# A change to a kernel

A Trainium2 kernel in raw Bass. Each change is traced through the code before it is run; then its result is given, and at the end why.

## The inputs

From the reference program:

~~~python
D_MODEL = 1024
BATCH = 1
SEQ = 512
DEPTH = 2
N_META = 16
EPS = 1e-6
ROPE_THETA = 10000.0
Q_BLOCK = 128
N_BRANCHES = 3
POOL_WINDOWS = (2, 4, 8, 16)
N_POOL_GROUPS = 4
C_A = D_MODEL
POOL_GROUP_DIM = C_A // N_POOL_GROUPS
RWKV_HEAD_DIM = 64
C_B = D_MODEL
RWKV_HEADS = C_B // RWKV_HEAD_DIM
RWKV_DECAY_RANK = 64
RWKV_A_RANK = 64
RWKV_GATE_RANK = 128
RWKV_VRES_RANK = 32
RWKV_GN_EPS = 64e-5
DSA_HEADS = 16
DSA_NOPE_DIM = 64
DSA_ROPE_DIM = 32
DSA_V_DIM = 64
C_C = DSA_HEADS * DSA_V_DIM
DSA_Q_RANK = 256
DSA_KV_RANK = 128
IDX_HEADS = 8
IDX_DIM = 64
IDX_ROPE_DIM = 32
MAX_TOPK = 256
N_GROUPS = 4
EXPERTS_PER_GROUP = 4
N_EXPERTS = N_GROUPS * EXPERTS_PER_GROUP
EXPERT_TOPK = 2
EXPERT_HIDDEN = 256
C_SHIFT = 3 * C_B + RWKV_DECAY_RANK + RWKV_A_RANK + RWKV_GATE_RANK
C_DSA_IN = DSA_Q_RANK + DSA_KV_RANK + DSA_ROPE_DIM + IDX_DIM + IDX_HEADS
C_IN = N_BRANCHES * D_MODEL + C_A + C_SHIFT + C_DSA_IN
kernel_name = 'hybrid_pool_rwkv7_dsa_hiermoe'
~~~

The reference program's inputs, by name, type and shape:

~~~text
x: float32 [1, 512, 1024]
meta_tokens: float32 [16, 1024]
norm_mix: float32 [2, 1024]
w_in: float32 [2, 1024, 7912]
mu_shift: float32 [2, 3328]
pool_w: float32 [2, 4, 256, 256]
pool_scale: float32 [2, 1024]
rwkv_w0: float32 [2, 1024]
rwkv_w2: float32 [2, 64, 1024]
rwkv_a0: float32 [2, 1024]
rwkv_a2: float32 [2, 64, 1024]
rwkv_g2: float32 [2, 128, 1024]
rwkv_k_k: float32 [2, 1024]
rwkv_k_a: float32 [2, 1024]
rwkv_r_k: float32 [2, 16, 64]
rwkv_ln_w: float32 [2, 1024]
rwkv_ln_b: float32 [2, 1024]
vres_w_down: float32 [1, 1024, 32]
vres_mu: float32 [1, 32]
vres_v0: float32 [1, 1024]
vres_v2: float32 [1, 32, 1024]
mla_q_norm: float32 [2, 256]
mla_kv_norm: float32 [2, 128]
mla_w_uq: float32 [2, 256, 1536]
mla_w_uk: float32 [2, 16, 128, 64]
mla_w_uv: float32 [2, 16, 128, 64]
idx_w_q: float32 [2, 256, 512]
idx_k_norm_w: float32 [2, 64]
idx_k_norm_b: float32 [2, 64]
w_proj_a: float32 [2, 1024, 1024]
w_proj_b: float32 [2, 1024, 1024]
w_proj_c: float32 [2, 1024, 1024]
w_out: float32 [2, 1024, 1024]
norm_ffn: float32 [2, 1024]
router_w_group: float32 [2, 1024, 4]
router_b_group: float32 [2, 4]
router_w_expert: float32 [2, 1024, 16]
router_b_expert: float32 [2, 16]
expert_w1: float32 [2, 16, 1024, 256]
expert_w3: float32 [2, 16, 1024, 256]
expert_w2: float32 [2, 16, 256, 1024]
norm_final: float32 [1024]
~~~

## The kernel

This version passes the check below. Parts that the changes do not touch are left out, as marked.

~~~python
import numpy as np
import concourse.bass as bass
from concourse import mybir
from contextlib import ExitStack
D, SEQ, N_META, DEPTH = 1024, 512, 16, 2
T = SEQ + N_META
P = 128
KD = D // P
HALF = T // 2
CH = 96
NCH = -(-T // CH)
TP = NCH * CH
RT = T // NCH
NPAIR = 8
RING = 4
EPS = 1e-6
GN_EPS = 64e-5
TOPK = min(256, SEQ // 4)
LEVELS = [2, 4, 8, 16, 32, 64]
# ... lines 20 to 25 stand in the diff
FIRST, _n = {}, 0
for _k, _v in ROUNDS.items():
# ... lines 28 to 31 left out
for _k, _v in (("ident", 128), ("ones", 128), ("headones", 128), ("perm", 128), ("cos", T), ("sin", T),
               ("reset", T), ("grams", 4 * CH), ("low1", CH), ("level", (1 + len(LEVELS)) * CH), ("causal", CH),
# ... lines 34 to 50 left out
class Steps:
    def __init__(self, sem, names):
        self.sem, self.names, self.next = sem, list(names), 0
        self.place = {n: i for i, n in enumerate(self.names)}
    def inc(self, name):
        assert self.names[self.next] == name, (self.names[self.next], name)
        self.next = (self.next + 1) % len(self.names)
        return self.sem
    def at(self, turn, name):
        return (turn + 1) * len(self.names) + self.place[name] + 1
    def before(self, turn, name):
        return turn * len(self.names) + self.place[name] + 1
def trunk_program(nc, x_t, consts, params, stream, out_t):
# ... lines 64 to 69 left out
    with ctx:
        def sb(name, shape):
            return ctx.enter_context(nc.sbuf_tensor(name, shape, f32))
        def sem(name):
            return ctx.enter_context(nc.semaphore(name))
# ... lines 75 to 79 left out
        ring = sb("ring", [P, RING, KD * P])
# ... lines 81 to 83 left out
        ps = ctx.enter_context(nc.psum_tensor("ps", [P, 8, 512], f32))
# ... lines 85 to 87 left out
        ident, ones, headones, perm, cos, sin = map(c, ("ident", "ones", "headones", "perm", "cos", "sin"))
        def pc(name, j=0, rows=P):
            o, n = PARAMS[name]
            return par[0:rows, ds(o + j, 1)] if not isinstance(j, int) else par[0:rows, o + j:o + j + 1]
# ... lines 92 to 104 left out
        def acc(bank, rows=slice(0, P)):
            return ps[rows, bank:bank + 2, 0:HALF]
        def two(ap):
            return ap.rearrange("p (a b) -> p a b", a=2)
# ... lines 109 to 114 left out
        passed = {k: sem(f"{k}_passed") for k in ("PE", "DVE", "Activation", "Pool")}
        def alone(eng):
            eng.sem_inc(passed[eng.engine.name], 1)
        phase_of = {"pe": 0, "dve": 0, "act": 0, "pool": 0}
        def next_phase(eng, me, layer):
# ... lines 120 to 126 left out
            alone(eng)
        norm_pe = Steps(sem("norm_pe"), ["sum"])
        norm_act = Steps(sem("norm_act"), ["sq0", "sq1", "sq2", "sq3", "sq4", "sq5", "sq6", "sq7", "sqrt"])
        norm_dve = Steps(sem("norm_dve"), ["mean"])
# ... lines 131 to 151 stand in the diff
        pool_pe = Steps(sem("pool_pe"), [f"p{j}" for j in range(8)] + [f"y{j}" for j in range(8)])
        pool_act = Steps(sem("pool_act"), [f"p{j}" for j in range(8)] + [f"y{j}" for j in range(8)])
        pool_dve = Steps(sem("pool_dve"), [f"p{j}" for j in range(8)])
        lat_pe = Steps(sem("lat_pe"), ["cq0", "cq1", "ckv", "kidx", "kr", "qsum", "kvsum", "mean", "var", "kperm",
                                       "rperm", "q0", "q1", "q2", "q3", "qp0", "qp1", "qp2", "qp3", "w"])
        lat_act = Steps(sem("lat_act"), ["cq0", "cq1", "ckv", "kidx", "kr", "sq", "std", "var", "std2",
                                         "q0", "q1", "q2", "q3", "w"])
        lat_dve = Steps(sem("lat_dve"), ["means", "latents", "center", "var", "kidx", "ropes", "rope0", "rope1",
# ... lines 160 to 200 left out
        lr_wa, lr_g, lr_v = t(T), t(T), t(T)
        raw_r, raw_k, raw_v = t(T + 1), t(T + 1), t(T + 1)
        pr, pk, pv = t(T), t(T), t(TP)
        tz, ta, tv, pg, pg_now = t(T), t(T), t(T), t(T), t(T)
        sqk, cum, kk, kh, bonus = t(T), t(T), t(T), t(T), t(T)
        G, Gi, Gx, vfb = t(T), t(T), t(T), t(T)
        ar = t(2, TP)
        bb, kb_ = t(TP), t(TP)
        arh = t(4, TP)
# ... lines 210 to 213 left out
        half_w0, half_a0, half_v0 = t(8), t(8), t(8)
# ... lines 215 to 217 left out
        inv_t = area_m(2 * NCH, CH, rows=CH)
        inv = area_m(2 * NCH, CH, rows=CH)
        lv_a = area_m(2 * NCH, CH, rows=CH)
        lv_as = [lv_a[:, 4 * x:4 * x + 4, :] for x in range(3)]
        lv_ts = [lv_t[:, 4 * x:4 * x + 4, :] for x in range(3)]
# ... lines 223 to 272 left out
        def _(pe):
            mm = nc.tensor.matmul
# ... lines 275 to 289 left out
            def let_go():
                pe.drain().then_inc(w_free[used.pop()], 1)
# ... lines 292 to 299 left out
            def halves(lhsT, rhs, bank, rows=slice(0, P), start=True, stop=True):
                for hf in range(2):
                    last = mm(ps[rows, bank + hf, 0:HALF], lhsT, rhs[:, hf * HALF:(hf + 1) * HALF],
                              start=start, stop=stop)
                return last
            def norm(turn, n=KD):
                for j in range(n):
                    pe.wait_ge(norm_act.sem, norm_act.at(turn, f"sq{j}"))
# ... lines 308 to 310 left out
            with pe.Fori(0, DEPTH) as l:
# ... lines 312 to 317 left out
                project(2, rnd, u, 4, low_pe.inc("vres"))
                release(3, rnd)
                next_phase(pe, "pe", l)
                def prepare(turn, rnd, first, last):
# ... lines 322 to 329 stand in the diff
                                pe.wait_ge(A.sem, A.at(turn, free))
                            halves(ring[rw, 0, n * P:(n + 1) * P], src[rw, :], b).then_inc(prep_pe.inc(name), 1)
                            if n == 3:
# ... lines 333 to 344 stand in the diff
                        if kb == 7:
                            mm_.then_inc(prep_pe.inc(name), 1)
# ... lines 347 to 353 stand in the diff
                    def act_did(name):
                        pe.wait_ge(A.sem, A.at(it, name))
# ... lines 356 to 374 stand in the diff
                            mm(ps[0:CH, b + hd, 0:2 * CH], bb[:, cc], a_r, start=True, stop=True)
# ... lines 376 to 408 stand in the diff
                        dve_did(f"nm{LEVELS[-1]}_2" if i == 0 else f"s{i - 1}")
                        mm(ps[0:CH, 0, 0:P], ar[:, 0, cc], state, start=True, stop=False, skip_group_check=True)
                        for hd in range(2):
# ... lines 412 to 424 stand in the diff
                        tr = tile_rows(i)
                        c2 = slice(i * CH, i * CH + tr)
                        mm(ps[:, 2, 0:tr], state, ar[:, 1, c2], start=True, stop=False, skip_group_check=True)
                        for hd in range(2):
                            rw = slice(64 * hd, 64 * hd + 64)
                            mm(ps[rw, 2, 0:tr], us[0:CH, rw], gr[:, 2 * i + hd, CH:CH + tr],
                               start=False, stop=False, skip_group_check=True)
                            last = mm(ps[rw, 2, 0:tr], tmv[:, rw], gr[:, 2 * i + hd, 3 * CH:3 * CH + tr],
                                      start=False, stop=True, skip_group_check=True)
                        last.then_inc(S.inc(f"o{i}"), 1)
                        if i < NCH - 1:
# ... lines 436 to 453 stand in the diff
                pair(NPAIR - 1, False)
                next_phase(pe, "pe", l)
                def merge(phase, k):
                    with pe.Fori(0, 4) as q:
                        it, rnd = l * 12 + 4 * k + q, rnd0 + FIRST[phase] + q
                        for n in range(2):
                            pe.wait_ge(merge_dve.sem, merge_dve.before(it, f"m{n}"))
# ... lines 461 to 488 left out
                def act_did(name):
                    pe.wait_ge(A.sem, A.at(l, name))
                def dve_did(name):
                    pe.wait_ge(V.sem, V.at(l, name))
# ... lines 493 to 533 left out
                for n, (i, hd) in enumerate(IDX):
# ... lines 535 to 539 left out
                    rw = slice(64 * (hd % 2), 64 * (hd % 2) + 64)
# ... lines 541 to 547 left out
                with pe.Fori(0, 2) as q:
                    it, rnd = l * 2 + q, rnd0 + FIRST["heads"] + q
                    S, A, V = att_pe, att_act, att_dve
                    def act_did(name):
                        pe.wait_ge(A.sem, A.at(it, name))
                    def dve_did(name):
                        pe.wait_ge(V.sem, V.at(it, name))
                    for hd in range(8):
# ... lines 556 to 582 left out
                        for step in range(NCH + 2):
# ... lines 584 to 605 left out
                            if step >= 2:
                                i = step - 2
                                act_did(f"pt{i}_{hd}")
                                rw = slice(64 * z, 64 * z + 64)
# ... lines 610 to 664 left out
        def _(act):
# ... lines 666 to 670 left out
            def norm(turn):
                for j in range(KD):
                    A_(n_sq[:, j, :], h[:, j, :], ACT.Square).then_inc(norm_act.inc(f"sq{j}"), 1)
                act.wait_ge(norm_dve.sem, norm_dve.at(turn, "mean"))
                A_(n_rs, n_rs, ACT.Sqrt).then_inc(norm_act.inc("sqrt"), 1)
            with act.Fori(0, DEPTH) as l:
# ... lines 677 to 679 left out
                for name, dst, b in (("wa", raw_r, 0), ("g", raw_k, 2), ("vres", raw_v, 4)):
                    act.wait_ge(low_pe.sem, low_pe.at(l, name))
                    A_(two(dst[:, 1:]), acc(b), ACT.Copy).then_inc(low_act.inc(name), 1)
                act.wait_ge(low_dve.sem, low_dve.at(l, "shift"))
                A_(lr_wa[0:64, :], lr_wa[0:64, :], ACT.Tanh)
                A_(lr_g, lr_g, ACT.Tanh, scale=0.5).then_inc(low_act.inc("tanh"), 1)
                next_phase(act, "act", l)
                def evacuate(turn, q, *names):
# ... lines 688 to 702 stand in the diff
                    A_(G, cum, ACT.Exp)
                    A_(Gi, cum, ACT.Exp, scale=-1.0)
                    A_(Gx, Gx, ACT.Exp).then_inc(prep_act.inc("G"), 1)
                def key_squares(turn):
                    act.wait_ge(prep_dve.sem, prep_dve.at(turn, "kk"))
                    A_(sqk, kk, ACT.Square).then_inc(prep_act.inc("sq"), 1)
# ... lines 709 to 730 stand in the diff
                            pe_did(f"d{i - 1}")
                        A_(us[0:CH, :], ps[0:CH, 1, 0:P], ACT.Copy).then_inc(S.inc(f"u{i}"), 1)
# ... lines 733 to 758 stand in the diff
                next_phase(act, "act", l)
                def merge(k):
                    with act.Fori(0, 4) as q:
                        it = l * 12 + 4 * k + q
                        for n in range(2):
                            act.wait_ge(merge_dve.sem, merge_dve.before(it, f"m{n}"))
                            act.wait_ge(merge_pe.sem, merge_pe.at(it, f"g{n}"))
                            A_(two(g_tanh[:, n, :]), acc(4 * n + 2), ACT.Tanh, scale=0.5
# ... lines 767 to 769 left out
                for j in range(8):
# ... lines 771 to 773 left out
                    A_(two(p_raw[:, j % 2, :]), acc(2 * (j % 4)), ACT.Copy).then_inc(pool_act.inc(f"p{j}"), 1)
# ... lines 775 to 780 left out
                def pe_did(name):
                    act.wait_ge(lat_pe.sem, lat_pe.at(l, name))
                def dve_did(name):
                    act.wait_ge(lat_dve.sem, lat_dve.at(l, name))
# ... lines 785 to 818 left out
                with act.Fori(0, 2) as q:
                    it = l * 2 + q
                    S = att_act
                    def pe_did(name):
                        act.wait_ge(att_pe.sem, att_pe.at(it, name))
                    def dve_did(name):
                        act.wait_ge(att_dve.sem, att_dve.at(it, name))
                    for hd in range(8):
# ... lines 827 to 836 left out
                        for step in range(NCH + 2):
                            if step < NCH:
# ... lines 839 to 841 left out
                                A_(es[0:tr, k, 0:wd], es[0:tr, k, 0:wd], ACT.Exp, bias=mx[0:tr, k:k + 1],
                                   scale=ATT_SCALE, accum_out=rs[0:tr, k:k + 1]).then_inc(S.inc(f"e{i}_{hd}"), 1)
# ... lines 844 to 852 left out
                            if step >= 2:
                                i = step - 2
                                b, tr = 5 + 2 * (i % 2), tile_rows(i)
                                rw = slice(64 * z, 64 * z + 64)
# ... lines 857 to 870 left out
                A_(two(comb_t), acc(2, slice(0, 16)), ACT.Copy).then_inc(S.inc("ct"), 1)
                next_phase(act, "act", l)
                with act.Fori(0, 4) as g:
                    gi = l * 4 + g
                    for e in range(4):
                        act.wait_ge(grp_pe.sem, grp_pe.at(gi, f"c{e}"))
                        A_(two(comb_b[:, e, :]), acc(2 * e), ACT.Copy).then_inc(grp_act.inc(f"c{e}"), 1)
                    with act.Fori(0, 4) as e:
                        it = gi * 4 + e
                        for n in range(2):
                            act.wait_ge(exp_pe.sem, exp_pe.at(it, f"a{n}"))
                            act.wait_ge(exp_dve.sem, exp_dve.before(it, f"h{n}"))
                            A_(two(e_tanh[:, n, :]), acc(4 * n), ACT.Tanh, scale=0.5).then_inc(exp_act.inc(f"t{n}"), 1)
                next_phase(act, "act", l)
# ... lines 885 to 891 stand in the diff
            for q in range(NPAIR):
                pool.dma_start(v_first[q], vfb).then_inc(vf_out, 16)
            pool.wait_ge(loaded, 16 * (KD + 1))
            pool.wait_ge(vf_out, 16 * NPAIR)
# ... lines 896 to 903 stand in the diff
                                   ).then_inc(vf_out, 16)
                    if more:
                        pool.wait_ge(vf_out, 16 * (NPAIR + 1) + 16 * it)
                        alone(pool)
                        pool.dma_start(vfb, v_first[ds(q + 1, 1)].rearrange("a p b -> p (a b)")).then_inc(vf_in, 16)
                    for n, lv in enumerate(LEVELS):
                        o = CONSTS["level"][0] + (n + 1) * CH
                        mask = cst[0:CH, o:o + CH].rearrange("p (a b) -> p a b", a=1).to_broadcast([CH, 4, CH])
                        for x in range(3):
                            if n == 0:
                                pool.wait_ge(pair_dve.sem, pair_dve.at(it, f"gram{2 * x + 1}"))
                            else:
# ... lines 916 to 924 stand in the diff
                for _ in range(N_PHASES - 2):
                    next_phase(pool, "pool", l)
        @block.vector
        def _(dve):
            V = nc.vector
            for S in DVE_STEPS:
                dve.sem_inc(S.sem, len(S.names))
            dve.wait_ge(loaded, 16 * (KD + 1))
            dve.wait_ge(zeroed, 1)
            def norm(turn, gains):
                dve.wait_ge(norm_pe.sem, norm_pe.at(turn, "sum"))
                V.tensor_scalar(two(n_rs), acc(0), 1.0 / D, EPS, ALU.mult, ALU.add).then_inc(norm_dve.inc("mean"), 1)
                dve.wait_ge(norm_act.sem, norm_act.at(turn, "sqrt"))
# ... lines 938 to 947 left out
            def shift(dst, raw, mu, tmp):
                V.tensor_tensor(tmp, raw[:, 0:T], raw[:, 1:T + 1], ALU.subtract)
                dve.drain()
                return V.scalar_tensor_tensor(dst, tmp, mu, raw[:, 1:T + 1], ALU.mult, ALU.add)
            with dve.Fori(0, DEPTH) as l:
# ... lines 953 to 966 left out
                dve.wait_ge(low_act.sem, low_act.at(l, "vres"))
                shift(lr_v, raw_v, pc("mu_vres"), tv).then_inc(low_dve.inc("shift"), 1)
# ... lines 969 to 971 left out
                P_ = prep_dve
                def decay(turn):
                    dve.wait_ge(prep_act.sem, prep_act.at(turn, "z"))
                    rate = -0.5 * float(np.exp(-0.5))
                    V.tensor_scalar(tz, tz, rate, rate, ALU.mult, ALU.add)
                    dve.drain()
                    V.tensor_tensor_scan(cum, c("reset"), tz, 0.0, ALU.mult, ALU.add)
                    dve.drain()
                    V.tensor_tensor(Gx, cum, tz, ALU.subtract).then_inc(P_.inc("c"), 1)
                def sigmoids(turn):
                    dve.wait_ge(prep_act.sem, prep_act.at(turn, "vres"))
                    V.tensor_scalar(ta, ta, 0.5, 0.5, ALU.mult, ALU.add)
# ... lines 984 to 1005 stand in the diff
                    dve.drain()
                    V.scalar_tensor_tensor(tmp, tmp, pc("later"), tv, ALU.mult, ALU.mult)
                    dve.drain()
                    V.tensor_tensor(v, v, tmp, ALU.add)
                    dve.drain()
                    V.tensor_tensor(tv, v, vfb, ALU.subtract)
# ... lines 1012 to 1035 stand in the diff
                    def pe_did(name):
                        dve.wait_ge(pair_pe.sem, pair_pe.at(it, name))
                    def act_did(name):
                        dve.wait_ge(pair_act.sem, pair_act.at(it, name))
                    V.memset(state, 0.0)
# ... lines 1041 to 1053 stand in the diff
                    o = CONSTS["level"][0]
                    lv1 = cst[0:CH, o:o + CH].rearrange("p (a b) -> p a b", a=1).to_broadcast([CH, 4, CH])
                    i96 = ident[0:CH, 0:CH].rearrange("p (a b) -> p a b", a=1).to_broadcast([CH, 4, CH])
                    for x in range(3):
                        it4, iv4 = inv_t[:, 4 * x:4 * x + 4, :], inv[:, 4 * x:4 * x + 4, :]
# ... lines 1059 to 1061 left out
                        V.tensor_tensor(it4, it4, i96, ALU.add)
                        dve.drain().then_inc(S.inc(f"one{x}"), 1)
# ... lines 1064 to 1096 stand in the diff
                    V.reciprocal(otmp, otmp)
                    dve.drain()
                    V.tensor_tensor(pairs_o, pairs_o, otmp, ALU.mult)
                    dve.drain()
                    V.tensor_scalar(pairs_o, pairs_o, pc("ln_w", q), pc("ln_b", q), ALU.mult, ALU.add)
                    dve.drain()
                    V.tensor_tensor(pairs_o, pairs_o, bonus, ALU.add)
# ... lines 1104 to 1112 stand in the diff
                V.memset(arh, 0.0)
                dve.drain()
                first = l * NPAIR
                decay(first)
# ... lines 1117 to 1125 stand in the diff
                next_phase(dve, "dve", l)
                def merge(k):
                    with dve.Fori(0, 4) as q:
                        it = l * 12 + 4 * k + q
                        for n in range(2):
# ... lines 1131 to 1135 left out
                            dst = m[:, ds(2 * q + n, 1), :].rearrange("p a b -> p (a b)")
                            if k == 0:
                                last = V.tensor_scalar(dst, g_tmp[:, n, :], 0.5, None, ALU.mult)
                            else:
                                last = V.scalar_tensor_tensor(dst, g_tmp[:, n, :], 0.5, dst, ALU.mult, ALU.add)
# ... lines 1141 to 1144 left out
                for j in range(8):
                    w = POOL_WINDOWS[j // 2]
                    dve.wait_ge(pool_act.sem, pool_act.at(l, f"p{j}"))
                    src, k = p_raw[:, j % 2, :], 1
                    bufs = [p_a, p_b]
                    while k < w:
                        dst = bufs[0]
# ... lines 1152 to 1154 left out
                        src, k = dst, 2 * k
                        bufs.reverse()
                    dst = bufs[0]
# ... lines 1158 to 1165 left out
                def pe_did(name):
                    dve.wait_ge(lat_pe.sem, lat_pe.at(l, name))
                def act_did(name):
                    dve.wait_ge(lat_act.sem, lat_act.at(l, name))
# ... lines 1170 to 1187 left out
                V.tensor_scalar(two(l_tmp), acc(6), 1.0 / 64, EPS, ALU.mult, ALU.add).then_inc(S.inc("var"), 1)
# ... lines 1189 to 1206 left out
                for n, (i, hd) in enumerate(IDX):
# ... lines 1208 to 1212 left out
                    else:
                        last = V.scalar_tensor_tensor(sc, relu_b[0:tr, z, 0:wd], wtok[0:tr, i, hd:hd + 1], sc,
# ... lines 1215 to 1231 left out
                with dve.Fori(0, 2) as q:
                    it = l * 2 + q
                    S = att_dve
                    def pe_did(name):
                        dve.wait_ge(att_pe.sem, att_pe.at(it, name))
                    def act_did(name):
                        dve.wait_ge(att_act.sem, att_act.at(it, name))
# ... lines 1239 to 1241 left out
                    for hd in range(8):
# ... lines 1243 to 1246 left out
                        for step in range(NCH + 1):
                            if step < NCH:
# ... lines 1249 to 1258 left out
                                V.tensor_tensor_reduce(
                                    out=parts(es[0:tr, k, 0:wd], i), in0=scores(b, i), in1=parts(sel_of(i), i),
                                    scale=1.0, scalar=NEG_CAUSAL, op0=ALU.add, op1=ALU.max,
# ... lines 1262 to 1389 left out
    inv = np.float32(10000.0) ** (-np.arange(0, 32, 2, dtype=np.float32) / np.float32(32))
# ... lines 1391 to 1450 left out
        for mat, row, col in mats:
# ... lines 1452 to 1454 left out
        wi, lv = w["w_in"][l], max(l - 1, 0)
# ... lines 1456 to 1535 left out
~~~

## The check

Each version is built for the chip and then run in the instruction-level simulator with its race detector on. The run must end, and the outputs must be finite and agree with the reference within bounds. A version can fail by a data race, a semaphore race, a deadlock, NaN or inf, wrong values, a read of memory that it has not written, or a refusal by the build. The simulator fills memory that was never written with NaN and refuses most reads of bytes that still belong to an earlier tile.

## Change 1, to the kernel above

~~~diff
--- before.py
+++ after.py
@@ -20,6 +20,7 @@
 NEG_CAUSAL, TAKEN, NEG_BIAS = -3.0e38, -3.2e38, -1.0e30
 IDX_SCALE = 8 ** -0.5 * 64 ** -0.5
 ATT_SCALE = (64 + 32) ** -0.5
+GRAM_BANKS = (4, 6, 2, 0)
 POOL_WINDOWS = (2, 4, 8, 16)
 ROUNDS = {"lowrank": 1, "pairs": 8, "merge_b": 4, "pool": 3, "merge_a": 4, "dsa_in": 2, "heads": 2,
           "merge_c": 4, "out": 2, "moe": 24}
@@ -131,21 +132,22 @@
         low_pe = Steps(sem("low_pe"), ["wa", "g", "vres"])
         low_act = Steps(sem("low_act"), ["wa", "g", "vres", "tanh"])
         low_dve = Steps(sem("low_dve"), ["shift"])
-        prep_pe = Steps(sem("prep_pe"), ["z", "a", "g", "vres", "r", "k", "v", "kk"])
-        prep_act = Steps(sem("prep_act"), ["z", "a", "g", "vres", "r", "G", "k", "v", "sq", "norm", "heads"])
-        prep_dve = Steps(sem("prep_dve"), ["c", "kk", "rkk", "v", "kkmax", "ab", "rbk"])
-        pair_pe = Steps(sem("pair_pe"), ["tb", "tk", "tv", "bonus"] + [f"gram{i}" for i in range(NCH)]
+        prep_pe = Steps(sem("prep_pe"), ["z", "a", "g", "vres", "r", "k", "kk", "v"])
+        prep_act = Steps(sem("prep_act"), ["z", "a", "g", "vres", "G", "r", "k", "sq", "norm", "v"])
+        prep_dve = Steps(sem("prep_dve"), ["c", "r", "kk", "rkk", "kkmax", "a", "rbk", "v"])
+        prep_pool = Steps(sem("prep_pool"), ["r"])
+        pair_pe = Steps(sem("pair_pe"), ["tb", "tk", "gram0", "gram1", "tv", "bonus"] + [f"gram{i}" for i in range(2, NCH)]
                         + [f"{s}{lv}_{x}" for lv in LEVELS for s in ("t", "nm") for x in range(3)]
                         + [f"{s}{i}" for i in range(NCH) for s in "xuod" if (s, i) != ("d", NCH - 1)]
                         + ["mean", "var"])
         pair_act = Steps(sem("pair_act"), ["tb", "tk", "tv"] + [f"t{lv}_{x}" for lv in LEVELS for x in range(3)]
                          + [f"{s}{i}" for i in range(NCH) for s in ("u", "o")] + ["sq", "std"])
-        pair_dve = Steps(sem("pair_dve"), ["bonus"] + [f"gram{i}" for i in range(NCH)] + [f"one{x}" for x in range(3)]
+        pair_dve = Steps(sem("pair_dve"), ["gram0", "gram1", "bonus"] + [f"gram{i}" for i in range(2, NCH)] + [f"one{x}" for x in range(3)]
                          + [f"nm{lv}_{x}" for lv in LEVELS for x in range(3)]
                          + [f"{s}{i}" for i in range(NCH) for s in "xs" if (s, i) != ("s", NCH - 1)]
                          + ["cen", "var", "y"])
         vf_in, vf_out = sem("vf_in"), sem("vf_out")
-        pair_pool = Steps(sem("pair_pool"), [f"lv{lv}_{x}" for lv in LEVELS for x in range(3)])
+        pair_pool = Steps(sem("pair_pool"), ["ar"] + [f"lv{lv}_{x}" for lv in LEVELS for x in range(3)])
         merge_pe = Steps(sem("merge_pe"), ["p0", "g0", "p1", "g1"])
         merge_act = Steps(sem("merge_act"), ["g0", "g1"])
         merge_dve = Steps(sem("merge_dve"), ["m0", "m1"])
@@ -322,8 +324,8 @@
                     A = prep_act
                     for n in range(first, last):
                         if n < 4:
-                            name, rw, src, b, free = (("z", slice(0, 64), lr_wa, 4, None), ("a", slice(64, 128), lr_wa, 6, None),
-                                                      ("g", slice(0, P), lr_g, 4, "z"), ("vres", slice(0, 32), lr_v, 6, "a"))[n]
+                            name, rw, src, b, free = (("z", slice(0, 64), lr_wa, 6, None), ("a", slice(64, 128), lr_wa, 6, "z"),
+                                                      ("g", slice(0, P), lr_g, 6, "a"), ("vres", slice(0, 32), lr_v, 6, "g"))[n]
                             if n == 0:
                                 tile(0, rnd)
                             if free:
@@ -333,12 +335,12 @@
                                 used.append(0)
                             continue
                         k, kb = (n - 4) // 8, (n - 4) % 8
-                        name, b, free = (("r", 4, "g"), ("k", 6, "vres"), ("v", 4, "r"))[k]
+                        name, free = (("r", "vres"), ("k", "r"), ("v", "k"))[k]
                         if kb == 0:
                             pe.wait_ge(A.sem, A.at(turn, free))
                             tile(1 + k, rnd)
                         for hf in range(2):
-                            mm_ = mm(ps[:, b + hf, 0:HALF], ring[:, 1 + k, kb * P:(kb + 1) * P],
+                            mm_ = mm(ps[:, 6 + hf, 0:HALF], ring[:, 1 + k, kb * P:(kb + 1) * P],
                                      u[:, kb, hf * HALF:(hf + 1) * HALF], start=kb == 0, stop=kb == 7)
                             if kb == 0 and used:
                                 mm_.then_inc(w_free[used.pop()], 1)
@@ -347,7 +349,7 @@
                             used.append(1 + k)
                 def key_norm(turn):
                     pe.wait_ge(prep_act.sem, prep_act.at(turn, "sq"))
-                    halves(headones, sqk, 6).then_inc(prep_pe.inc("kk"), 1)
+                    halves(headones, sqk, 4).then_inc(prep_pe.inc("kk"), 1)
                 def pair(q, more):
                     it, rnd = l * NPAIR + q, rnd0 + FIRST["pairs"] + q
                     S, A, V = pair_pe, pair_act, pair_dve
@@ -356,19 +358,26 @@
                     def dve_did(name):
                         pe.wait_ge(V.sem, V.at(it, name))
                     pe.wait_ge(prep_dve.sem, prep_dve.at(it, "rbk"))
-                    for name, src, bank in (("tb", bb, 2), ("tk", kb_, 4), ("tv", pv, 6)):
+                    def token_major(name, src, bank):
                         for i in range(NCH):
                             last = nc.tensor.transpose(ps[0:CH, bank + i // 4, (i % 4) * P:(i % 4 + 1) * P],
                                                        src[:, i * CH:(i + 1) * CH], ident)
                         last.then_inc(S.inc(name), 1)
-                    halves(headones, tz, 0).then_inc(S.inc("bonus"), 1)
-                    pe.wait_ge(prep_act.sem, prep_act.at(it, "heads"))
+                    token_major("tb", bb, 4)
+                    token_major("tk", kb_, 6)
+                    pe.wait_ge(prep_pool.sem, prep_pool.at(it, "r"))
+                    pe.wait_ge(prep_dve.sem, prep_dve.at(it, "a"))
                     for i in range(NCH):
+                        if i == 2:
+                            pe.wait_ge(V.sem, V.before(it, "var"))
+                            pe.wait_ge(prep_dve.sem, prep_dve.at(it, "v"))
+                            token_major("tv", pv, 2)
+                            halves(headones, tz, 0).then_inc(S.inc("bonus"), 1)
                         if i < 3:
                             act_did(("tb", "tk", "tv")[i])
                         else:
                             dve_did("bonus" if i == 3 else f"gram{i - 4}")
-                        b = 2 * ((i + 1) % 4)
+                        b = GRAM_BANKS[i % 4]
                         cc = slice(i * CH, (i + 1) * CH)
                         for hd in range(2):
                             a_r = arh[:, 2 * hd:2 * hd + 2, cc]
@@ -376,33 +385,37 @@
                             mm(ps[0:CH, b + hd, 2 * CH:4 * CH], kb_[:, cc], a_r, start=True, stop=True)
                             last = mm(ps[0:CH, b + hd, 4 * CH:5 * CH], arh[:, 2 * hd, cc], bb[:, cc], start=True, stop=True)
                         last.then_inc(S.inc(f"gram{i}"), 1)
+                    gap_units = [0, 1, 2, 3, 4, 8, 12, 12, 16, 20, 20, 20, 20]
+                    def fill(upto, first):
+                        if more:
+                            prepare(it + 1, rnd + 1, first, upto)
                     for n, lv in enumerate(LEVELS):
                         for x in range(3):
                             pe.wait_ge(pair_pool.sem, pair_pool.at(it, f"lv{lv}_{x}"))
-                            if n == 0:
-                                dve_did(f"one{x}")
-                            else:
-                                dve_did(f"nm{LEVELS[n - 1]}_{2 if x == 0 else x}")
+                            dve_did(f"one{x}" if n == 0 else f"nm{LEVELS[n - 1]}_{x}")
+                            if x == 2:
+                                act_did(f"t{lv}_0")
                             for k in range(4):
-                                last = mm(ps[0:CH, x, k * CH:(k + 1) * CH], lv_as[x][:, k, :],
+                                last = mm(ps[0:CH, x % 2, k * CH:(k + 1) * CH], lv_as[x][:, k, :],
                                           inv[:, 4 * x + k, :], start=True, stop=True)
                             last.then_inc(S.inc(f"t{lv}_{x}"), 1)
+                        fill(gap_units[2 * n + 1], gap_units[2 * n])
                         for x in range(3):
                             act_did(f"t{lv}_{x}")
-                            if x == 2:
-                                dve_did(f"nm{lv}_0")
+                            if x != 1:
+                                if x == 2:
+                                    dve_did(f"nm{lv}_0")
+                                elif n > 0:
+                                    dve_did(f"nm{LEVELS[n - 1]}_2")
                             for k in range(4):
-                                last = mm(ps[0:CH, 3 + x % 2, k * CH:(k + 1) * CH], lv_ts[x][:, k, :],
+                                last = mm(ps[0:CH, 2 + x % 2, k * CH:(k + 1) * CH], lv_ts[x][:, k, :],
                                           inv_t[:, 4 * x + k, :], start=True, stop=True)
                             if lv != LEVELS[-1]:
                                 for k in range(4):
-                                    last = mm(ps[0:CH, 5 + x % 2, k * CH:(k + 1) * CH], inv_t[:, 4 * x + k, :],
+                                    last = mm(ps[0:CH, 4 + x % 2, k * CH:(k + 1) * CH], inv_t[:, 4 * x + k, :],
                                               lv_ts[x][:, k, :], start=True, stop=True)
                             last.then_inc(S.inc(f"nm{lv}_{x}"), 1)
-                    until = [1, 2, 3, 4, 6, 8, 10, 11, 12, 14, 16, 18, 20, 22, 24, 26, 27, 28]
-                    def fill(gap):
-                        if more:
-                            prepare(it + 1, rnd + 1, until[gap - 1] if gap else 0, until[gap])
+                        fill(gap_units[2 * n + 2], gap_units[2 * n + 1])
                     for i in range(NCH):
                         cc = slice(i * CH, (i + 1) * CH)
                         tmv = tm[:, 2, i * P:(i + 1) * P]
@@ -412,13 +425,15 @@
                             last = mm(ps[0:CH, 0, 64 * hd:64 * hd + 64], gr[:, 2 * i + hd, 2 * CH:3 * CH],
                                       tmv[:, 64 * hd:64 * hd + 64], start=False, stop=hd == 1, skip_group_check=True)
                         last.then_inc(S.inc(f"x{i}"), 1)
-                        fill(3 * i)
+                        if i == 0 and more:
+                            key_norm(it + 1)
+                        elif i < NCH - 1:
+                            fill(20 + 2 * i, 18 + 2 * i)
                         dve_did(f"x{i}")
                         for hd in range(2):
                             last = mm(ps[0:CH, 1, 64 * hd:64 * hd + 64], inv_t[:, 2 * i + hd, :],
                                       xs[0:CH, 64 * hd:64 * hd + 64], start=True, stop=True)
                         last.then_inc(S.inc(f"u{i}"), 1)
-                        fill(3 * i + 1)
                         act_did(f"u{i}")
                         if i >= 1:
                             act_did(f"o{i - 1}")
@@ -436,18 +451,16 @@
                             mm(ps[:, 3, 0:P], tm[:, 0, i * P:(i + 1) * P], us[0:CH, :], start=True, stop=False)
                             mm(ps[:, 3, 0:P], tm[:, 1, i * P:(i + 1) * P], tmv, start=False, stop=True
                                ).then_inc(S.inc(f"d{i}"), 1)
-                        fill(3 * i + 2)
                     act_did(f"o{NCH - 1}")
                     halves(headones, pairs_o, 0).then_inc(S.inc("mean"), 1)
                     if more:
-                        key_norm(it + 1)
+                        let_go()
                     act_did("sq")
                     halves(headones, otmp, 2).then_inc(S.inc("var"), 1)
-                    if more:
-                        let_go()
                 rnd = rnd0 + FIRST["pairs"]
-                prepare(l * NPAIR, rnd, 0, 28)
+                prepare(l * NPAIR, rnd, 0, 20)
                 key_norm(l * NPAIR)
+                prepare(l * NPAIR, rnd, 20, 28)
                 let_go()
                 with pe.Fori(0, NPAIR - 1) as q:
                     pair(q, True)
@@ -688,15 +701,14 @@
                     for name in names:
                         act.wait_ge(prep_pe.sem, prep_pe.at(turn, name))
                         if name == "z":
-                            last = A_(two(tz), acc(4), ACT.Tanh, bias=col(half_w0, q), scale=0.5)
+                            last = A_(two(tz), acc(6), ACT.Tanh, bias=col(half_w0, q), scale=0.5)
                         elif name == "a":
                             last = A_(two(ta), acc(6), ACT.Tanh, bias=col(half_a0, q), scale=0.5)
                         elif name == "vres":
                             last = A_(two(tv), acc(6), ACT.Tanh, bias=col(half_v0, q), scale=0.5)
                         else:
-                            dst, b = {"g": (pg, 4), "r": (raw_r[:, 1:], 4), "k": (raw_k[:, 1:], 6),
-                                      "v": (raw_v[:, 1:], 4)}[name]
-                            last = A_(two(dst), acc(b), ACT.Copy)
+                            dst = {"g": pg, "r": raw_r[:, 1:], "k": raw_k[:, 1:], "v": raw_v[:, 1:]}[name]
+                            last = A_(two(dst), acc(6), ACT.Copy)
                         last.then_inc(prep_act.inc(name), 1)
                 def decays(turn):
                     act.wait_ge(prep_dve.sem, prep_dve.at(turn, "c"))
@@ -709,22 +721,28 @@
                 def key_norm(turn):
                     act.wait_ge(prep_dve.sem, prep_dve.at(turn, "kkmax"))
                     A_(sqk, sqk, ACT.Sqrt).then_inc(prep_act.inc("norm"), 1)
-                    act.wait_ge(prep_dve.sem, prep_dve.at(turn, "ab"))
-                    A_(arh[64:128, 2:4, 0:T], ar[64:128, :, 0:T], ACT.Copy).then_inc(prep_act.inc("heads"), 1)
                 def pair(q, more):
                     it = l * NPAIR + q
                     S, E, V = pair_act, pair_pe, pair_dve
                     def pe_did(name):
                         act.wait_ge(E.sem, E.at(it, name))
-                    for k, (name, b) in enumerate((("tb", 2), ("tk", 4), ("tv", 6))):
+                    for k, (name, b) in enumerate((("tb", 4), ("tk", 6), ("tv", 2))):
                         pe_did(name)
                         A_(tm[:, k, 0:4 * P], ps[0:CH, b, 0:4 * P], ACT.Copy)
                         A_(tm[:, k, 4 * P:6 * P], ps[0:CH, b + 1, 0:2 * P], ACT.Copy).then_inc(S.inc(name), 1)
                     for lv in LEVELS:
+                        if more:
+                            evacuate(it + 1, q + 1, *{4: ("a",), 8: ("vres",)}.get(lv, ()))
                         for x in range(3):
                             pe_did(f"t{lv}_{x}")
-                            A_(lv_ts[x], ps[0:CH, x, 0:4 * CH].rearrange("p (a b) -> p a b", a=4), ACT.Copy
+                            A_(lv_ts[x], ps[0:CH, x % 2, 0:4 * CH].rearrange("p (a b) -> p a b", a=4), ACT.Copy
                                ).then_inc(S.inc(f"t{lv}_{x}"), 1)
+                        if more:
+                            if lv == 8:
+                                decays(it + 1)
+                            evacuate(it + 1, q + 1, *{2: ("z",), 4: ("g",), 16: ("r",), 32: ("k",)}.get(lv, ()))
+                    if more:
+                        key_squares(it + 1)
                     for i in range(NCH):
                         pe_did(f"u{i}")
                         if i >= 1:
@@ -733,26 +751,22 @@
                         pe_did(f"o{i}")
                         tr = tile_rows(i)
                         A_(pairs_o[:, i * CH:i * CH + tr], ps[:, 2, 0:tr], ACT.Copy).then_inc(S.inc(f"o{i}"), 1)
-                        if more and i == 3:
-                            decays(it + 1)
-                        elif more:
-                            evacuate(it + 1, q + 1, *{0: ("z", "a", "g"), 1: ("vres",), 2: ("r",), 4: ("k",),
-                                                      5: ("v",)}[i])
-                    if more:
-                        key_squares(it + 1)
+                        if more and i == 1:
+                            key_norm(it + 1)
+                        if more and i == NCH - 2:
+                            evacuate(it + 1, q + 1, "v")
                     act.wait_ge(V.sem, V.at(it, "cen"))
                     A_(otmp, pairs_o, ACT.Square).then_inc(S.inc("sq"), 1)
                     act.wait_ge(V.sem, V.at(it, "var"))
                     A_(otmp, otmp, ACT.Sqrt).then_inc(S.inc("std"), 1)
-                    if more:
-                        key_norm(it + 1)
                 def col(ap, q):
                     return ap[:, q:q + 1] if isinstance(q, int) else ap[:, ds(q, 1)]
-                evacuate(l * NPAIR, 0, "z", "a", "g", "vres", "r")
+                evacuate(l * NPAIR, 0, "z", "a", "g", "vres")
                 decays(l * NPAIR)
-                evacuate(l * NPAIR, 0, "k", "v")
+                evacuate(l * NPAIR, 0, "r", "k")
                 key_squares(l * NPAIR)
                 key_norm(l * NPAIR)
+                evacuate(l * NPAIR, 0, "v")
                 with act.Fori(0, NPAIR - 1) as q:
                     pair(q, True)
                 pair(NPAIR - 1, False)
@@ -885,7 +899,8 @@
             norm(DEPTH * 2)
         @block.gpsimd
         def _(pool):
-            pool.sem_inc(pair_pool.sem, len(pair_pool.names))
+            for S in (prep_pool, pair_pool):
+                pool.sem_inc(S.sem, len(S.names))
             pool.memset(vfb, 0.0)
             pool.drain().then_inc(zeroed, 1)
             pool.wait_ge(zeroed, 1)
@@ -896,8 +911,22 @@
             with pool.Fori(0, DEPTH) as l:
                 for _ in range(2):
                     next_phase(pool, "pool", l)
+                def receptance(turn):
+                    pool.drain()
+                    pool.wait_ge(prep_act.sem, prep_act.at(turn, "G"))
+                    pool.wait_ge(prep_dve.sem, prep_dve.at(turn, "r"))
+                    nc.gpsimd.tensor_tensor(arh[0:64, 1, 0:T], pr[0:64, :], G[0:64, :], ALU.mult)
+                    nc.gpsimd.tensor_tensor(arh[64:128, 3, 0:T], pr[64:128, :], G[64:128, :], ALU.mult)
+                    pool.drain().then_inc(prep_pool.inc("r"), 1)
                 def pair(q, more):
                     it = l * NPAIR + q
+                    pool.drain()
+                    pool.wait_ge(pair_pe.sem, pair_pe.before(it, f"o{NCH - 1}"))
+                    pool.wait_ge(prep_dve.sem, prep_dve.at(it, "a"))
+                    alone(pool)
+                    nc.gpsimd.tensor_copy(ar[0:64, :, :], arh[0:64, 0:2, :])
+                    nc.gpsimd.tensor_copy(ar[64:128, :, :], arh[64:128, 2:4, :])
+                    pool.drain().then_inc(pair_pool.inc("ar"), 1)
                     pool.wait_ge(prep_dve.sem, prep_dve.at(it, "v"))
                     alone(pool)
                     pool.dma_start(v_first[ds(q, 1)].rearrange("a p b -> p (a b)") if more else v_first[q], vfb
@@ -916,9 +945,12 @@
                                 pool.wait_ge(pair_pe.sem, pair_pe.at(it, f"t{LEVELS[n - 1]}_{x}"))
                             nc.gpsimd.tensor_tensor(lv_as[x], gr[:, 4 * x:4 * x + 4, 0:CH], mask, ALU.mult
                                                     ).then_inc(pair_pool.inc(f"lv{lv}_{x}"), 1)
+                    if more:
+                        receptance(it + 1)
                 pool.wait_ge(vf_out, 16 * NPAIR + 16 * NPAIR * l)
                 alone(pool)
                 pool.dma_start(vfb, v_first[0]).then_inc(vf_in, 16)
+                receptance(l * NPAIR)
                 with pool.Fori(0, NPAIR - 1) as q:
                     pair(q, True)
                 pair(NPAIR - 1, False)
@@ -984,22 +1016,44 @@
                     V.tensor_scalar(tv, tv, 0.5, 0.5, ALU.mult, ALU.add)
                 def receptance(turn, q):
                     dve.wait_ge(prep_act.sem, prep_act.at(turn, "r"))
-                    shift(pr, raw_r, pc("mu_r", q), kh)
+                    shift(pr, raw_r, pc("mu_r", q), kh).then_inc(P_.inc("r"), 1)
                 def keys_of(turn, q):
                     dve.drain()
                     dve.wait_ge(prep_act.sem, prep_act.at(turn, "k"))
                     shift(pk, raw_k, pc("mu_k", q), kh)
                     dve.drain()
                     V.tensor_scalar(kk, pk, pc("k_k", q), None, ALU.mult).then_inc(P_.inc("kk"), 1)
+                def decayed_keys(turn, q):
                     V.tensor_scalar(kh, ta, -1.0, pc("k_a", q), ALU.add, ALU.mult)
                     dve.drain()
                     V.scalar_tensor_tensor(kh, kh, 1.0, pk, ALU.add, ALU.mult)
                     dve.drain()
+                def bonus_terms(turn, q):
                     V.scalar_tensor_tensor(tz, pr, pc("r_k", q), kh, ALU.mult, ALU.mult).then_inc(P_.inc("rkk"), 1)
-                def values(turn, q):
+                    dve.wait_ge(prep_pe.sem, prep_pe.at(turn, "kk"))
+                    V.tensor_scalar(two(sqk), acc(4), 1e-24, None, ALU.max).then_inc(P_.inc("kkmax"), 1)
+                def unit_keys(turn, q):
+                    dve.wait_ge(prep_act.sem, prep_act.at(turn, "norm"))
+                    V.reciprocal(sqk, sqk)
+                    dve.drain()
+                    V.tensor_tensor(kk, kk, sqk, ALU.mult)
+                    dve.drain()
+                def abar(turn, q):
+                    V.scalar_tensor_tensor(arh[0:64, 0, 0:T], kk[0:64, :], -1.0, Gx[0:64, :], ALU.mult, ALU.mult)
+                    V.scalar_tensor_tensor(arh[64:128, 2, 0:T], kk[64:128, :], -1.0, Gx[64:128, :], ALU.mult,
+                                           ALU.mult)
+                    dve.drain().then_inc(P_.inc("a"), 1)
+                def bbar_kbar(turn, q):
+                    V.tensor_tensor(kk, kk, ta, ALU.mult)
+                    V.tensor_tensor(kb_[:, 0:T], kh, Gi, ALU.mult)
+                    dve.drain()
+                    V.tensor_tensor(bb[:, 0:T], kk, Gi, ALU.mult)
+                    dve.drain().then_inc(P_.inc("rbk"), 1)
+                def shifted_values(turn, q):
                     dve.wait_ge(prep_act.sem, prep_act.at(turn, "v"))
+                    shift(pv[:, 0:T], raw_v, pc("mu_v", q), pk)
+                def values(turn):
                     v, tmp = pv[:, 0:T], raw_v[:, 1:T + 1]
-                    shift(v, raw_v, pc("mu_v", q), pk)
                     dve.drain()
                     dve.wait_ge(vf_in, 16 * (turn + 1))
                     V.tensor_tensor(tmp, vfb, v, ALU.subtract)
@@ -1012,24 +1066,7 @@
                     dve.drain()
                     V.scalar_tensor_tensor(vfb, tv, pc("first"), vfb, ALU.mult, ALU.add)
                     dve.drain().then_inc(P_.inc("v"), 1)
-                def key_square_sums(turn):
-                    dve.wait_ge(prep_pe.sem, prep_pe.at(turn, "kk"))
-                    V.tensor_scalar(two(sqk), acc(6), 1e-24, None, ALU.max).then_inc(P_.inc("kkmax"), 1)
-                def chunk_inputs(turn):
-                    dve.wait_ge(prep_act.sem, prep_act.at(turn, "norm"))
-                    V.reciprocal(sqk, sqk)
-                    dve.drain()
-                    V.tensor_tensor(kk, kk, sqk, ALU.mult)
-                    V.tensor_tensor(ar[:, 1, 0:T], pr, G, ALU.mult)
-                    dve.drain()
-                    V.scalar_tensor_tensor(ar[:, 0, 0:T], kk, -1.0, Gx, ALU.mult, ALU.mult)
-                    dve.drain().then_inc(P_.inc("ab"), 1)
-                    V.tensor_tensor(kk, kk, ta, ALU.mult)
-                    V.tensor_copy(arh[0:64, 0:2, 0:T], ar[0:64, :, 0:T])
-                    dve.drain()
-                    V.tensor_tensor(bb[:, 0:T], kk, Gi, ALU.mult)
-                    V.tensor_tensor(kb_[:, 0:T], kh, Gi, ALU.mult)
-                    dve.drain().then_inc(P_.inc("rbk"), 1)
+                CHUNK_PARTS = (decayed_keys, bonus_terms, unit_keys, abar, bbar_kbar, shifted_values)
                 def pair(q, more):
                     it = l * NPAIR + q
                     S = pair_dve
@@ -1041,13 +1078,14 @@
                     V.tensor_copy(gend.rearrange("p (a b) -> p a b", b=1),
                                   G[:, 0:(NCH - 1) * CH].rearrange("p (a b) -> p a b", b=CH)[:, :, CH - 1:CH])
                     V.tensor_copy(pg_now, pg)
-                    pe_did("bonus")
-                    V.tensor_tensor(two(bonus), acc(0), two(pv[:, 0:T]), ALU.mult).then_inc(S.inc("bonus"), 1)
                     gmask = c("grams", CH).rearrange("p (a b) -> p a b", a=1).to_broadcast([CH, 2, 4 * CH])
                     low1 = c("low1", CH).rearrange("p (a b) -> p a b", a=1).to_broadcast([CH, 2, CH])
                     for i in range(NCH):
+                        if i == 2:
+                            pe_did("bonus")
+                            V.tensor_tensor(two(bonus), acc(0), two(pv[:, 0:T]), ALU.mult).then_inc(S.inc("bonus"), 1)
                         pe_did(f"gram{i}")
-                        b = 2 * ((i + 1) % 4)
+                        b = GRAM_BANKS[i % 4]
                         V.tensor_tensor(gr[:, 2 * i:2 * i + 2, :], ps[0:CH, b:b + 2, 0:4 * CH], gmask, ALU.mult)
                         V.tensor_tensor(inv[:, 2 * i:2 * i + 2, :], ps[0:CH, b:b + 2, 4 * CH:5 * CH], low1, ALU.mult)
                         dve.drain().then_inc(S.inc(f"gram{i}"), 1)
@@ -1064,33 +1102,34 @@
                     for lv in LEVELS:
                         for x in range(3):
                             pe_did(f"nm{lv}_{x}")
-                            for dst, b in ((inv_t, 3 + x % 2), (inv, 5 + x % 2))[0:1 if lv == LEVELS[-1] else 2]:
+                            for dst, b in ((inv_t, 2 + x % 2), (inv, 4 + x % 2))[0:1 if lv == LEVELS[-1] else 2]:
                                 V.tensor_tensor(dst[:, 4 * x:4 * x + 4, :], dst[:, 4 * x:4 * x + 4, :],
                                                 ps[0:CH, b, 0:4 * CH].rearrange("p (a b) -> p a b", a=4), ALU.add)
                             dve.drain().then_inc(S.inc(f"nm{lv}_{x}"), 1)
+                        if more and lv == 2:
+                            decay(it + 1)
+                        if more and lv == 8:
+                            sigmoids(it + 1)
+                        if more and lv == 16:
+                            receptance(it + 1, q + 1)
+                        if more and lv == 32:
+                            keys_of(it + 1, q + 1)
                     for i in range(NCH):
                         pe_did(f"x{i}")
                         V.tensor_copy(xs[0:CH, :], ps[0:CH, 0, 0:P]).then_inc(S.inc(f"x{i}"), 1)
+                        if more:
+                            CHUNK_PARTS[i](it + 1, q + 1)
                         if i < NCH - 1:
                             pe_did(f"d{i}")
                             V.tensor_tensor(state, state, ps[:, 3, 0:P], ALU.add)
                             dve.drain()
                             V.scalar_tensor_tensor(state, state, gend[:, i:i + 1], headones, ALU.mult,
                                                    ALU.mult).then_inc(S.inc(f"s{i}"), 1)
-                        if more and i == 1:
-                            decay(it + 1)
-                        if more and i == 2:
-                            sigmoids(it + 1)
-                        if more and i == 3:
-                            receptance(it + 1, q + 1)
-                    if more:
-                        keys_of(it + 1, q + 1)
                     pe_did("mean")
                     V.scalar_tensor_tensor(two(pairs_o), acc(0), -1.0 / 64, two(pairs_o), ALU.mult, ALU.add
                                            ).then_inc(S.inc("cen"), 1)
                     if more:
-                        values(it + 1, q + 1)
-                        key_square_sums(it + 1)
+                        values(it + 1)
                     pe_did("var")
                     V.tensor_scalar(two(otmp), acc(2), 1.0 / 64, GN_EPS, ALU.mult, ALU.add).then_inc(S.inc("var"), 1)
                     act_did("std")
@@ -1104,9 +1143,6 @@
                     dve.drain()
                     y_q = y[:, q, :] if isinstance(q, int) else y[:, ds(q, 1), :].rearrange("p a b -> p (a b)")
                     V.tensor_tensor(y_q, pairs_o, pg_now, ALU.mult).then_inc(S.inc("y"), 1)
-                    if more:
-                        chunk_inputs(it + 1)
-                V.memset(ar[:, :, T:TP], 0.0)
                 V.memset(bb[:, T:TP], 0.0)
                 V.memset(kb_[:, T:TP], 0.0)
                 V.memset(pv[:, T:TP], 0.0)
@@ -1117,9 +1153,10 @@
                 sigmoids(first)
                 receptance(first, 0)
                 keys_of(first, 0)
-                values(first, 0)
-                key_square_sums(first)
-                chunk_inputs(first)
+                dve.drain()
+                for part in CHUNK_PARTS:
+                    part(first, 0)
+                values(first)
                 with dve.Fori(0, NPAIR - 1) as q:
                     pair(q, True)
                 pair(NPAIR - 1, False)
~~~

### Trace

1. Hunks in order.
 - `GRAM_BANKS = (4, 6, 2, 0)` is added.
 - The step lists `prep_*` and `pair_*` are reordered. `prep_pool` ["r"] and pair_pool "ar" are new.
 - PE `prepare`: all seven projections use banks 6,7, each waiting for the previous evacuation.
 - PE `key_norm`: bank 6 becomes 4.
 - PE pair start: tb goes to 4,5, tk to 6,7, and tv to 2,3 later; bonus stays on 0,1; gram banks change.
 - PE solve: t on 0,1, nm on 2,3 and 4,5, with projections in the gaps.
 - PE chunk loop and prologue: `key_norm` at i=0, v at i=1..4, `let_go` moved.
 - ACT: evacuations move into the level loop, and "heads" is removed.
 - Pool: `receptance` writes arh slots 1 and 3; arh is copied to ar.
 - DVE: `CHUNK_PARTS`, one per chunk; abar is written straight into arh; `values` is split; the ar pad memset is removed.

2. Do the `inc` names come in list order? NCH = 6.
 - PE, looping: gaps (0,1), (1,2), (2,3), (3,4) give z, a, g, vres. Then 4..8 and 8..12 give r, 12..16 and 16..20 give k. Chunk 0 gives kk, and 20..28 over i=1..4 gives v. The list is z a g vres r k kk v.
 - ACT: z after level 2, a before 4, g after 4, vres before 8, G after 8, r after 16, k after 32, sq, norm at i=1, v at i=4. This matches.
 - DVE: c, r, kk, then rkk and kkmax (part 1), a (part 3), rbk (part 4), v in `values`. This matches. The prologues emit the same orders, so the assertion holds.

3. Can the gaps deadlock? The "a" gap follows nm2 and waits for act z, which comes after ACT's t2 copies. The r gap follows t8 and waits for vres, evacuated before ACT waits for t8. The k gap starts after nm16 and waits for r, evacuated after t16. The v gap at i=1 waits for k, evacuated after t32. ACT's norm at i=1 needs kkmax, which DVE produces in part 1 after x1, from kk issued at PE chunk 0. Every wait points at earlier work, so no cycle appears.

4. Solve banks. t_2 shares bank 0 with t_0, and `if x == 2: act_did(f"t{lv}_0")` closes that. nm_2 shares 2 and 4 with nm_0, closed by `dve_did(f"nm{lv}_0")`. The next level's nm_0 waits for the previous nm_2, and its nm_1 is covered by the t-loop wait for x=1. The z projection lands on 6,7, where gram5 was. Before it PE waits for "one2", which DVE signals after all gram reads.

5. Gram stage. gram0 (4,5) waits act tb; gram1 (6,7) waits act tk; gram2 (2,3) waits act tv; gram3 (0,1) waits DVE bonus; gram4 waits gram0; gram5 waits gram1. The late tv and bonus wait `V.before(it, "var")`, so the previous pair's mean and var reads are finished. key_norm's bank 4 follows the nm64_2 wait, and tb follows rbk, which DVE signals after its kkmax read.

6. arh and ar. DVE writes arh slots 0 and 2, Pool slots 1 and 3, with pads from `V.memset(arh, 0.0)`. PE waits for both "a" and Pool "r". Pool copies all 576 columns into ar, so the removed ar pad memset has a replacement writer. Before overwriting ar, Pool waits for the previous o5. Chunk x0 of PE follows waits on later Pool "lv" steps. Is arh rewritten too early? abar of the next turn runs at DVE chunk 3, after nm steps that depend on those "lv" steps, hence on the copy. The Pool operands are all SBUF. These closures hold.

7. Banks 6,7 from the v projection to tk. The last reader of v is ACT: `last = A_(two(dst), acc(6), ACT.Copy)` for name "v". The next writer is `token_major("tk", kb_, 6)`, writing 4 transposes to bank 6 and 2 to bank 7. Which wait separates them? The only one at the start of the pair is `pe.wait_ge(prep_dve.sem, prep_dve.at(it, "rbk"))`. DVE signals rbk in `bbar_kbar`, while `prep_act.at(turn, "v")` is awaited only in `shifted_values`, the next part. rbk therefore says nothing about v.

8. Does another wait cover it in the loop? At the end of a pair PE executes `act_did("sq")`. ACT issues that Square after `evacuate(it + 1, q + 1, "v")`, and the Trainium skill's PSUM page states that ScalarE's queue is strict FIFO. The sq step follows v's evacuation, so pairs 1 to 7 are closed by that line.

9. Does it cover pair 0? There is no preceding pair. The PE prologue is `prepare(l * NPAIR, rnd, 0, 20)`, `key_norm`, `prepare(l * NPAIR, rnd, 20, 28)`, `let_go()`, then pair 0.
 - Inside the v projection the ACT wait is `A.at(turn, free)` with free = "k". `let_go` drains PE only.
 - ACT runs `key_norm(l * NPAIR)` and then `evacuate(l * NPAIR, 0, "v")`.
 - For turn 0, prep_act has 10 names: norm is 10+8+1 = 19 and v is 20. prep_dve has 8 names: rbk is 8+6+1 = 15.
 - DVE reaches 15 after waiting for prep_act 19, never 20. PE then passes, sends tb to 4,5 and tk straight to 6,7.
 - tk's later waits, prep_pool "r" and prep_dve "a", come after the transposes; Pool "r" depends on ACT G and DVE r only.

 Nothing orders ACT's v read against PE's tk write, in either layer.

10. Could timing hide it? DVE needs several instructions between norm and rbk, so ACT may often finish first, but v's projection waits for its own weight tile, and no semaphore carries the order. The skill's PSUM page says a TensorE write and a ScalarE access of one bank and quadrant at once is a collision that hardware does not arbitrate. The old code had rbk after `values`, which waited for v; moving rbk ahead dropped that transitive order.

11. Remaining scratch. tz is rewritten by ACT z after the PE bonus read and the grams. pg is copied to pg_now before g at level 4. raw_v as scratch in `values` follows shifted_values with a drain. vfb waits vf_in. These close.

12. Weighing. Names, gaps, solve banks and arh hold. The one open place is pair 0 of each layer: an ACT read of banks 6,7 for v and a PE write of tk with no wait between them. A detector that follows semaphore order should report it in layer 0, before any output value matters. The forecast is a data race on PSUM banks 6,7.

Verdict before the run: it fails with a data race (chance of passing: 14 in 100).

### Result

The version failed with a data race.

~~~text
PsumBankConflict: PSUM bank conflict (core 0): PE WRITE(ps) and the earlier Activation READ(ps) both use PSUM bank 6, partitions 0-31, and nothing orders them: the earlier instruction is Activation instruction #28 and engine PE is only synchronized with Activation instructions through #27.
Prior Instruction I-4523 : ACT Activation wait:S[prep_pe]>=R[Activation_tmp_4520] out=[dt.float32@scratch_set+2643:[[26400, 128], [1, 528]]] in=[dt.float32@ps_set+3072:[[4096, 128], [512, 2], [1, 264]], 0, 1, 0] func=ActivationFunctionType.Copy  update:S[prep_act]++1
Current Instruction I-374 :  PE Matmult out=[dt.float32@ps_set+3072:[[4096, 96], [1, 128]]] in=[dt.float32@cst_set:[[3460, 128], [1, 128]], dt.float32@scratch_set+13923:[[26400, 128], [1, 96]]] start_tensor_calc=True stop_tensor_calc=True is_transpose=True tile_size=(128, 128) tile_position=(0, 0) 
~~~

## Trying a fix

Step 9 found it: Activation #28, the `func=Copy` read at `ps_set+3072` (bank 6), is the prologue's v evacuation; PE I-374 is tk's first transpose there. PE knows Activation only through #27, norm, via rbk. PE must wait for v before tk; tb on 4,5 can still precede it.

~~~diff
--- before.py
+++ after.py
@@ -365,4 +365,5 @@
                         last.then_inc(S.inc(name), 1)
                     token_major("tb", bb, 4)
+                    pe.wait_ge(prep_act.sem, prep_act.at(it, "v"))
                     token_major("tk", kb_, 6)
                     pe.wait_ge(prep_pool.sem, prep_pool.at(it, "r"))
~~~

The wait orders ACT's v read of banks 6 and 7 before tk in pair 0 of both layers; in later pairs `act_did("sq")` already implies it. ACT's v evacuation waits for the v projection, which PE issues before the pair, and the ACT steps ahead of it rest on no PE work behind the new wait, so no deadlock follows. The next prep_act increment, z of the next turn, follows PE's own z projection. No step count changes. The remaining risk is a second fault in the Pool copies or left-out lines; none shows in the printed ones. Chance of passing: 85 in 100.

The patched version failed with a data race.

~~~text
RaceCondition: Single-core race (core 0)
WRITE(scratch) without proper synchronization with prior op READ(scratch) which is DVE instruction #164, but this WRITE is only synchronized with DVE instructions through #163.
Prior Instruction I-7532 : DVE TensorTensor out=[dt.float32@y_set:R[DVE_tmp_7537][[4224, 128], [1, 528]]] in=[dt.float32@scratch_set+25280:[[26400, 128], [1, 528]], dt.float32@scratch_set+6915:[[26400, 128], [1, 528]]] op=AluOpType.mult  update:S[pair_dve]++1
Current Instruction I-7164 : DVE TensorCopy out=[dt.float32@scratch_set+6915:[[26400, 128], [1, 528]]] in=[dt.float32@scratch_set+6387:[[26400, 128], [1, 528]]] 
~~~

### A second try, on top of the first

The bank conflict no longer shows; a fault that it had hidden now does. The prior op, I-7532, is DVE #164: the last product of a pair, `V.tensor_tensor(y_q, pairs_o, pg_now, ALU.mult)`, reading `scratch_set+6915`. The current op, I-7164, is the next pair's `V.tensor_copy(pg_now, pg)`, writing those 528 columns; DVE is synchronized only through #163. Between them stand a memset of `state` and the copy to `gend`, neither of which waits for the product. Before the change, `chunk_inputs(it + 1)` followed y, and its drains closed this write after read. The change moved its parts to `CHUNK_PARTS`, ahead of y, and left no drain behind. A wait that covers y, or an explicit drain, must stand between y and the copy. Directly before the copy a drain covers the loop's back edge and the step from the loop to the last pair. The other moved DVE parts keep a drain or a semaphore chain between conflicting accesses.

~~~diff
--- before.py
+++ after.py
@@ -1079,4 +1079,5 @@
                     V.tensor_copy(gend.rearrange("p (a b) -> p a b", b=1),
                                   G[:, 0:(NCH - 1) * CH].rearrange("p (a b) -> p a b", b=CH)[:, :, CH - 1:CH])
+                    dve.drain()
                     V.tensor_copy(pg_now, pg)
                     gmask = c("grams", CH).rearrange("p (a b) -> p a b", a=1).to_broadcast([CH, 2, 4 * CH])
~~~

The drain completes y's read of `pg_now` before the copy overwrites it. It increments no semaphore, so every step count stays, and it waits only for earlier DVE work, so it adds no deadlock. It also settles y's read of `pairs_o` before DVE signals gram0, on which ACT's later o0 write depends. The first two faults each hid later code, so a third, perhaps in Pool's copies or a left-out line, is the remaining risk. Chance of passing: 80 in 100.

The patched version passed the check.

The passing run confirms that both races are gone; the patched version was not run on a chip. Each patch cures its fault. No run tested the drain without that wait.

## Why change 1 failed

Two rules decide the case. The Trainium skill's PSUM page says that hardware does not arbitrate between a TensorE write and a ScalarE access to one bank and quadrant. In the kernel before the change v and tk also shared banks, 4 and 5, but rbk was signalled after `values` had waited for v.

The second rule is the race detector's, as its message shows: a DVE write over bytes that an earlier DVE instruction reads needs that read known complete, and program order alone does not supply it.

For the first fault, a chip would be harmed whenever the two accesses overlap (collision error, wrong read data), or if tk landed first and replaced v.

The trace in hindsight. Steps 7 and 9 decided the first fault, and step 9's counts of 19, 20 and 15 hold.

Step 1 is false in "each waiting for the previous evacuation": z's entry has free `None`, so six of the seven wait. Step 1 also says that the `pair_*` lists are reordered and that the evacuations move into the level loop: `pair_act` is unchanged, and v's evacuation stays in the chunk loop, now at i = 4. Nothing rests on these.

The first run settles step 10's doubt whether timing could hide the race from the checker. It did not reach layer 1, so step 9's "in either layer" was not tested without the wait.

Step 11 tested `pg_now` against ACT's g only and missed DVE's own y product, which reads it at the end of the preceding pair. The second run refutes its "These close" there, and with it step 12's "The one open place".

To carry over. When a change moves a semaphore step ahead of a wait it used to follow, list every PSUM bank and every SBUF buffer whose reuse relied on that step transitively, and check the prologue's first trip separately, where the previous trip's closing waits do not exist. When it moves a block away from the end of a loop body, also check which drains left with it, and compare the last reads of one trip with the first writes of the next.
